# A change to a kernel

A Trainium2 kernel in raw Bass. Each change is traced through the code before it is run; then its result is given, and at the end why.

## The inputs

From the reference program:

~~~python
D_MODEL = 1024
BATCH = 1
SEQ = 256
DEPTH = 2
N_MIXERS = 4
N_MEM = 256
EPS = 1e-6
NEG = -1e30
D_FF = ((8 * D_MODEL // 3 + 255) // 256) * 256
POOL_WINDOWS = (2, 4, 8, 16)
POOL_GROUP = D_MODEL // len(POOL_WINDOWS)
NSA_HEADS = 16
NSA_KV_HEADS = 4
NSA_HEAD_DIM = D_MODEL // NSA_HEADS
NSA_CMP_BLOCK = 32
NSA_CMP_STRIDE = 16
NSA_SEL_BLOCK = 64
NSA_N_SELECT = 16
NSA_WINDOW = 512
NSA_CMP_HIDDEN = 4 * NSA_HEAD_DIM
NSA_Q_BLOCK = 64
NSA_KV_WIDTH = NSA_KV_HEADS * NSA_HEAD_DIM
NSA_FORCE = 1e4
NSA_IN_WIDTH = D_MODEL + 6 * NSA_KV_WIDTH + 3 * NSA_HEADS
GLA_HEADS = 4
GLA_DK = D_MODEL // 2 // GLA_HEADS
GLA_DV = D_MODEL // GLA_HEADS
GLA_GATE_RANK = 16
GLA_TAU = 16.0
GLA_CHUNK = 64
GLA_IN_WIDTH = 2 * GLA_HEADS * GLA_DK + 2 * GLA_HEADS * GLA_DV + GLA_GATE_RANK
CONV_WIDTH = 31
XATTN_HEADS = 4
XATTN_HEAD_DIM = D_MODEL // XATTN_HEADS
F32 = jnp.float32
DEPTH_2 = 1
HEAD_DIM = 64
DIFF_HEADS = 4
DIFF_V_DIM = 2 * HEAD_DIM
DSA_HEADS = 4
DSA_LATENT = 128
def setup_inputs(seed=0):
    out = dict(first_inputs(seed))
    for name, value in second_inputs(seed + 1).items():
        if name != "x":
            out[name + "_2"] = value
    return out
def setup_inputs(seed=0):
    import zlib
    import numpy as np
    out = dict(_drawn_inputs(seed))
    spreads = {}
    factors = {'ffn1_norm': 3.989,
     'mix_norm': 3.039,
     'xattn_norm': 8.0,
     'mem_norm': 8.0,
     'ffn2_norm': 5.268,
     'pool_b': 2.711,
     'norm_mix_2': 4.531,
     'gate_b_2': 8.0,
     'diff_lambda_2': 6.101,
     'diff_subln_2': 8.0,
     'dsa_kv_norm_2': 8.0,
     'norm_mlp_2': 3.582}
    for name, (base, spread) in spreads.items():
        noise = np.random.default_rng([zlib.crc32(name.encode()), seed]).standard_normal(out[name].shape)
        drawn = base * np.exp(spread * noise) if base else spread * noise
        out[name] = __import__('jax').numpy.asarray(drawn.astype(out[name].dtype))
    for name, factor in factors.items():
        out[name] = (out[name] * factor).astype(out[name].dtype)
    return out
~~~

## The kernel

This version passes the check below. Parts that the changes do not touch are left out, as marked.

~~~python
import math
from contextlib import ExitStack
import numpy as np
import concourse.bass as bass
from concourse import mybir
F32 = mybir.dt.float32
F32R = mybir.dt.float32r
ALU = mybir.AluOpType
ACT = mybir.ActivationFunctionType
AX = mybir.AxisListType.X
P = 128
D = 1024
S = 256
# ... lines 14 to 20 left out
SLOTS = 4
SLAB = 2048
NSA_H, NSA_G, NSA_R, NSA_DH = 16, 4, 4, 64
N_CMP, CMP_BLOCK, CMP_STRIDE, CMP_HID = 15, 32, 16, 256
# ... lines 25 to 32 left out
def constant_table():
# ... lines 34 to 39 left out
    n = np.arange(N_CMP)
    for t in range(T):
        end = n * CMP_STRIDE + CMP_BLOCK - 1
        c[:, C_CMP + 16 * t:C_CMP + 16 * t + N_CMP] = np.where(end[None, :] <= 128 * t + q, 0.0, NEG)
# ... lines 44 to 64 left out
    def next(self, slot):
        self.n[slot] += 1
        return self.n[slot]
# ... lines 68 to 70 left out
    def next(self, k=1):
        self.n += k
        return self.n
def build(nc, A, out):
    ds = bass.ds
    with ExitStack() as ctx:
        def sb(name, shape, dt=F32):
            return ctx.enter_context(nc.sbuf_tensor(name, shape, dt))
        def sem(name):
            return ctx.enter_context(nc.semaphore(name))
        raw = sb("raw", [P, SLOTS, SLAB])
        whi = sb("whi", [P, SLOTS, SLAB], F32R)
# ... lines 83 to 88 left out
        hT_hi = sb("hT_hi", [P, 4, S], F32R)
        hT_lo = sb("hT_lo", [P, 4, S], F32R)
        gain = sb("gain", [P, 2, D])
        cst = sb("cst", [P, C_HOT])
        area = sb("area", [P, 14000])
        zero = sb("zero", [P, 512], F32R)
        small = sb("small", [P, 64])
        ps = ctx.enter_context(nc.psum_tensor("ps", [P, 8, 512], F32))
        ident = cst[:, C_IDENT:C_IDENT + 128]
        ssq, rstd = small[:, 0:2], small[:, 4:6]
        minus_half = small[:, 6:8]
        nmx, den, rec = small[:, 8:14], small[:, 14:20], small[:, 20:26]
        landed = [sem(f"landed{s}") for s in range(SLOTS)]
        hi_ready = [sem(f"hi_ready{s}") for s in range(SLOTS)]
        lo_ready = [sem(f"lo_ready{s}") for s in range(SLOTS)]
        consumed = [sem(f"consumed{s}") for s in range(SLOTS)]
# ... lines 105 to 110 stand in the diff
        squared, rstd_made, cols_normed, rows_normed = (sem(n) for n in ("squared", "rstd_made", "cols_normed", "rows_normed"))
        rows_turned, aT_hi_made, aT_made = sem("rows_turned"), sem("aT_hi_made"), sem("aT_made")
        pool_step, dve_step = sem("pool_step"), sem("dve_step")
        act_evac, dve_evac = sem("act_evac"), sem("dve_evac")
        gate_half, silu_made, hid_made = sem("gate_half"), sem("silu_made"), sem("hid_made")
        hid_turned, hT_hi_made, hT_made = sem("hid_turned"), sem("hT_hi_made"), sem("hT_made")
        scored, maxed, exped, weighed = sem("scored"), sem("maxed"), sem("exped"), sem("weighed")
        probs_turned, probs_kept, pv_done = sem("probs_turned"), sem("probs_kept"), sem("pv_done")
        o_hi, o_kept = sem("o_hi"), sem("o_kept")
        cmp_scored, cmp_centred, cmp_exped, cmp_weighed = (sem(f"cmp_{n}") for n in ("scored", "centred", "exped", "weighed"))
        cmp_turned, cmp_kept = sem("cmp_turned"), sem("cmp_kept")
        cmp_hid_turned, cmp_hid_kept = sem("cmp_hid_turned"), sem("cmp_hid_kept")
        pos_in, w2_in, gelu_made, cmp_made = (sem(n) for n in ("pos_in", "w2_in", "gelu_made", "cmp_made"))
        cond_in, cond_made = sem("cond_in"), sem("cond_made")
        ada_landed, ada_used, ada_row, ada_out = sem("ada_landed"), sem("ada_used"), sem("ada_row"), [sem(f"ada_out{b}") for b in range(4)]
        ada_in, ada_summed, ada_ready, mod_kept = sem("ada_in"), sem("ada_summed"), sem("ada_ready"), sem("mod_kept")
        x_weighed, lam_made = sem("x_weighed"), sem("lam_made")
        hot_in, dist_made, dist_out, skew_in = (sem(n) for n in ("hot_in", "dist_made", "dist_out", "skew_in"))
        lam_summed, row_in, gate_b_in, bias_turned = (sem(n) for n in ("lam_summed", "row_in", "gate_b_in", "bias_turned"))
        summed, powered, index_scored, lat_kept = (sem(n) for n in ("summed", "powered", "index_scored", "lat_kept"))
        branch_done, branch_kept, mask_row = sem("branch_done"), sem("branch_kept"), sem("mask_row")
        stored, relu_made, index_read = sem("stored"), sem("relu_made"), sem("index_read")
        bias_kept, masked, lat_done, kvT_made = sem("bias_kept"), sem("masked"), sem("lat_done"), sem("kvT_made")
        lat_squared, yT_kept = sem("lat_squared"), sem("yT_kept")
# ... lines 135 to 150 left out
        vs = area[:, 8192:8704].rearrange("p (t n) -> p t n", t=T)
        vw = area[:, 8704:9216].rearrange("p (t n) -> p t n", t=T)
        gates = area[:, 9216:9312].rearrange("p (t n) -> p t n", t=T)
        blk = area[:, 9344:11264].rearrange("p (v j g n) -> p v j g n", v=2, j=16, g=4)
        nsaP = [area[:, 9344 + 2048 * b:11392 + 2048 * b].rearrange("p (r n) -> p r n", r=4) for b in range(2)]
        nsaPc = [a.rearrange("p (r n) -> p r n", r=4) for a in (area[:, 13440:13952], hsf[:, 512:1024])]
        cmpP = hsf[:, 0:512].rearrange("p (t h n) -> p t h n", t=T, h=NSA_H)[:, :, :, 0:N_CMP]
# ... lines 158 to 164 stand in the diff
        kcT = spare[:, 0:60]
        vcmp = spare[0:15, 64:320]
        aTf_hi = aT_hi[:, :, :].rearrange("p k s -> p (k s)")
        aTf_lo = aT_lo[:, :, :].rearrange("p k s -> p (k s)")
        yT = area[:, 0:2048].rearrange("p (k s) -> p k s", k=KD)
        yTf = area[:, 0:2048]
        mod = area[:, 0:3072]
# ... lines 172 to 230 left out
        def twice(slot):
            return (whi[:, slot, :].rearrange("p (g a n) -> p g a n", a=2, n=64),
# ... lines 233 to 450 left out
            def enter():
                if stages.n:
                    pool.wait_ge(stage_act, stages.n)
                    pool.wait_ge(stage_dve, stages.n)
                stages.next()
# ... lines 456 to 607 left out
        def _(act):
            stages, steps, uses, done = Count(), Count(), Uses(), Uses()
            c_sq, c_turned, c_ffn = Count(), Count(), Count()
            units, groups = Count(), Count()
            def enter(updates_x=False):
                if stages.n:
                    act.wait_ge(stage_dve, stages.n)
                    act.wait_ge(stage_act, stages.n)
                stages.next()
                fresh[0] = updates_x
                x_updates.next(int(updates_x))
# ... lines 619 to 634 left out
            def chunks(count, evac, doubled=(), transfers=(), after=None, within=None):
                for c in range(count):
                    if c + 1 == count and within:
                        split(2 * (count % 2))
                        within[1]()
                        split(2 * (count % 2) + 1)
                    elif c + 1 == count:
                        next_slabs(2 * (count % 2))
                    if c + 1 < count:
                        for s in range(2):
                            split(2 * ((c + 1) % 2) + s, doubled=c + 1 in doubled,
                                  transfers=dict(transfers).get(c + 1, 2))
                    pair = 2 * (c % 2)
                    done.next(pair)
                    act.wait_ge(consumed[pair + 1], done.next(pair + 1))
                    evac(c, half_of_banks(chunk_no.n)).then_inc(act_evac, 1)
                    chunk_no.next()
                    if after:
                        after(c)
            chunk_no = Count()
# ... lines 655 to 657 left out
            def turned(banks, some=range(4)):
                for b in some:
                    at = banks[b]
                    act.wait_ge(rows_turned, c_turned.next())
                    t, k = b // 2, 4 * (b % 2)
                    act.activation(aT_hi[:, k:k + 4, t * P:(t + 1) * P],
                                   ps[:, at, :].rearrange("p (k n) -> p k n", k=4), ACT.Copy).then_inc(aT_hi_made, 1)
            class Act:
# ... lines 666 to 697 left out
                def kv(self, l):
                    enter()
                    def evac(c, b):
# ... lines 701 to 710 left out
                    chunks(4, evac, after=square_rows)
                    leave()
                def ffn(self, w_in, w_out, mem=False, last=False):
# ... lines 714 to 724 left out
                    def second_half(i):
                        act.wait_ge(hid_turned, fb + i + 1)
                        act.activation(hT_hi[:, 0:2, :], ps[:, 6, :], ACT.Copy).then_inc(hT_hi_made, 1)
# ... lines 728 to 756 left out
                    act.activation(hT_hi[:, 2:4, 0:P], hid[:, 0], ACT.Copy).then_inc(tail_hi, 1)
                    split(0)
                    act.wait_ge(hid_turned, fb + rounds)
                    act.activation(hT_hi[:, 2:4, P:S], hid[:, 1], ACT.Copy).then_inc(hT_hi_made, 1)
# ... lines 761 to 794 left out
                def pool(self):
                    enter(updates_x=True)
                    split(2)
                    for b in range(4):
                        act.wait_ge(rows_turned, c_turned.next())
                        act.activation(aT_hi[:, 2 * b:2 * b + 2, :], ps[:, b, :], ACT.Copy).then_inc(aT_hi_made, 1)
                    done.next(2)
                    leave()
                def query(self, l):
                    enter()
                    def evac(c, b):
# ... lines 806 to 808 left out
                    def keep_q(c):
                        if c == 0:
                            act.wait_ge(q_turned, l + 1)
                            act.activation(qT[:, 0:2, :], ps[:, half_of_banks(chunk_no.n - 1), :], ACT.Copy, scale=1.0 / 16)\
                               .then_inc(q_kept, 1)
                    chunks(2, evac, after=keep_q, within=(None, lambda: [self.cross_exps(u) for u in range(4)]))
# ... lines 815 to 822 left out
                def cross(self, l):
                    enter()
                    of_values = half_of_banks(chunk_no.n - 1)
# ... lines 826 to 849 left out
                def project(self, w, gated=False, part=None):
# ... lines 851 to 861 left out
                    chunk_no.next(2)
                    act.drain().then_inc(act_evac, 2)
                    leave()
                def nsa_inputs(self):
                    enter()
                    def evac(c, b):
                        if c in (1, 2):
                            return act.activation(qT[:, 4 * c - 4:4 * c - 2, :], ps[:, b, :], ACT.Copy, scale=0.125)
                        if c in (3, 4):
                            return act.drain()
                        if c in (5, 6):
                            return act.activation((ksT, kwT)[c - 5][:, 0:2, :], ps[:, b, :], ACT.Copy)
                        if c == 0:
                            return act.activation(area[:, 8192:9216].rearrange("p (v t n) -> p t v n", v=2, t=2)[:, 0],
# ... lines 876 to 887 stand in the diff
                        if v == 0:
# ... lines 889 to 895 stand in the diff
                    act.wait_ge(cmp_made, 1)
                    act.activation(kcT, ps[:, 2, 0:60], ACT.Copy)
                    act.wait_ge(cmp_made, 2)
                    act.activation(vcmp, ps[0:15, 3, 0:256], ACT.Copy)
                    leave()
                def nsa_attend(self):
                    enter()
# ... lines 903 to 922 left out
                    def keep_cmp(gi):
# ... lines 924 to 926 left out
                        act.activation(nsaPc[gi % 2][0:N_CMP], ps[0:N_CMP, 6, :].rearrange("p (r q) -> p r q", r=4), ACT.Copy)\
# ... lines 928 to 946 left out
                def wide_inputs(self):
                    enter()
                    def evac(c, b):
# ... lines 950 to 958 left out
                        at = slice(512 * max(c - 1, 0), 512 * max(c - 1, 0) + 512)
                        act.wait_ge(dve_evac, chunk_no.n + 1)
# ... lines 961 to 973 left out
                    chunks(10, evac, transfers=[(1, 6)], after=rectify)
# ... lines 975 to 1013 left out
                def sparse_inputs(self):
                    enter()
                    def evac(c, b):
# ... lines 1017 to 1021 left out
                    def keep_result(c):
                        if c == 0:
                            act.wait_ge(act_evac, chunk_no.n)
# ... lines 1025 to 1032 left out
                    chunks(3, evac, after=keep_result, within=(None, lambda: [self.sparse_exps(u) for u in range(4)]))
# ... lines 1034 to 1039 left out
                def sparse(self):
                    enter()
                    mobas, dsas = Count(), Count()
                    of_moba = half_of_banks(chunk_no.n - 1)
# ... lines 1044 to 1061 left out
                    def out_hi():
                        t = dsas.n - 1
                        act.wait_ge(branch_done, 2 + t)
                        act.activation(aT_hi[:, 4:6, t * P:(t + 1) * P], ps[:, of_moba + 1, 0:256].rearrange("p (k q) -> p k q", k=2),
                                       ACT.Copy).then_inc(aT_hi_made, 1)
                    for u in range(16):
# ... lines 1068 to 1074 left out
                        if u == 13:
                            act.activation(aTf_hi[:, 0:1024], yTf[:, 0:1024], ACT.Copy).then_inc(aT_hi_made, 1)
# ... lines 1077 to 1079 left out
                    act.activation(aT_hi[:, 6:8, :], ps[:, of_moba, :].rearrange("p (k q) -> p k q", k=2), ACT.Copy).then_inc(aT_hi_made, 1)
# ... lines 1081 to 1089 left out
                def mlp(self):
# ... lines 1091 to 1119 left out
                    act.activation(hT_hi[:, :, 0:P], hid[:, 0], ACT.Copy).then_inc(tail_hi, 1)
                    act.wait_ge(hid_turned, fb + rounds)
                    act.activation(hT_hi[:, :, P:S], hid[:, 1], ACT.Copy).then_inc(hT_hi_made, 1)
# ... lines 1123 to 1130 left out
                def mlp_turned(self, i, fb):
                    act.wait_ge(hid_turned, fb + i + 1)
                    act.activation(hT_hi[:, :, :], ps[:, 6:8, :], ACT.Copy).then_inc(hT_hi_made, 1)
            program(Act())
        @block.vector
        def _(dve):
            stages, steps, uses, done = Count(), Count(), Uses(), Uses()
            c_turned, c_ffn = Count(), Count()
            units, groups, chunk_no = Count(), Count(), Count()
            def enter():
                if stages.n:
                    dve.wait_ge(stage_dve, stages.n)
                    dve.wait_ge(stage_act, stages.n)
                stages.next()
# ... lines 1145 to 1156 left out
            def split(slot, n=None, doubled=False):
# ... lines 1158 to 1160 left out
                if doubled:
                    hi, of = twice(slot)
                    lo = wlo[:, slot, :].rearrange("p (g a n) -> p g a n", a=2, n=64)
                else:
                    hi, of, lo = whi[:, slot, :], raw[:, slot, :], wlo[:, slot, :]
                dve.tensor_tensor(lo, of, hi, ALU.subtract).then_inc(lo_ready[slot], 1)
            def chunks(count, evac, doubled=(), after=None, within=None, inner=None):
                for c in range(count):
                    if c + 1 == count and within:
                        split(2 * (count % 2))
                        within[0]()
                        split(2 * (count % 2) + 1)
                        within[1]()
                    elif c + 1 == count:
                        next_slabs(2 * (count % 2))
                    if c + 1 < count:
                        for s in range(2):
                            split(2 * ((c + 1) % 2) + s, doubled=c + 1 in doubled)
                    if inner:
                        inner(c)
                    pair = 2 * (c % 2)
                    done.next(pair)
                    dve.wait_ge(consumed[pair + 1], done.next(pair + 1))
                    evac(c, half_of_banks(chunk_no.n)).then_inc(dve_evac, 1)
                    chunk_no.next()
                    if after:
                        after(c)
# ... lines 1188 to 1190 left out
            def lower(b, dst_hi, dst_lo, src):
                dve.wait_ge(aT_hi_made, c_turned.next())
                dve.tensor_tensor(dst_lo, src, dst_hi, ALU.subtract).then_inc(aT_made, 1)
# ... lines 1194 to 1211 left out
            class Dve:
# ... lines 1213 to 1267 left out
                def kv(self, l):
                    enter()
                    def evac(c, b):
# ... lines 1271 to 1277 left out
                def ffn(self, w_in, w_out, mem=False, last=False):
# ... lines 1279 to 1288 left out
                    def second_half(i):
                        dve.wait_ge(hT_hi_made, fb + i + 1)
                        dve.tensor_tensor(hT_lo[:, 0:2, :], ps[:, 6, :].rearrange("p (k n) -> p k n", k=2),
                                          hT_hi[:, 0:2, :], ALU.subtract).then_inc(hT_made, 1)
# ... lines 1293 to 1338 left out
                    dve.tensor_tensor(hT_lo[:, 2:4, 0:P], hid[:, 0], hT_hi[:, 2:4, 0:P], ALU.subtract).then_inc(tail_made, 1)
                    split(0)
                    dve.wait_ge(hT_hi_made, fb + rounds)
                    dve.tensor_tensor(hT_lo[:, 2:4, P:S], hid[:, 1], hT_hi[:, 2:4, P:S], ALU.subtract).then_inc(hT_made, 1)
# ... lines 1343 to 1369 left out
                def head(self):
                    stages.next()
                    dve.wait_ge(mod_kept, 4)
                    for t in range(T):
                        dve.wait_ge(rstd_made, 20 + 2 * (t + 1))
                        for c, done_with in enumerate((cols_normed, rows_normed)):
                            half = slice(512 * c, 512 * c + 512)
# ... lines 1377 to 1387 left out
                def pool(self):
# ... lines 1389 to 1394 left out
                    for b in range(4):
                        at = (slice(None), slice(2 * b, 2 * b + 2), slice(None))
# ... lines 1397 to 1408 left out
                def query(self, l):
                    enter()
                    def evac(c, b):
# ... lines 1412 to 1415 left out
                    def keep_q(c):
                        if c == 0:
                            dve.wait_ge(q_turned, l + 1)
                            dve.tensor_scalar(qT[:, 2:4, :], ps[:, half_of_banks(chunk_no.n - 1) + 1, :].rearrange("p (k n) -> p k n", k=2),
                                              1.0 / 16, None, ALU.mult).then_inc(q_kept, 1)
                    chunks(2, evac, after=keep_q, within=(lambda: [self.cross_top(u) for u in range(4)],
# ... lines 1422 to 1431 left out
                def cross(self, l):
                    enter()
                    of_values = half_of_banks(chunk_no.n - 1)
                    def out_lo(h):
                        dve.wait_ge(o_hi, groups.n + h + 1)
                        dve.tensor_tensor(aT_lo[:, 2 * h:2 * h + 2, :], ps[:, of_values + h % 2, :].rearrange("p (k n) -> p k n", k=2),
                                          aT_hi[:, 2 * h:2 * h + 2, :], ALU.subtract).then_inc(o_kept, 1)
# ... lines 1439 to 1447 left out
                def project(self, w, gated=False, part=None):
# ... lines 1449 to 1461 left out
                    banks = [half_of_banks(chunk_no.n + c) for c in range(2)]
# ... lines 1463 to 1470 left out
                    add(0, 1).then_inc(dve_evac, 1)
# ... lines 1472 to 1476 left out
                    def add_second(n=done.n[3]):
                        dve.wait_ge(consumed[3], n)
                        add(1, 1).then_inc(x_half, 1)
                        dve.drain().then_inc(dve_evac, 1)
# ... lines 1481 to 1485 left out
                    chunk_no.next(2)
                    leave()
                def nsa_inputs(self):
                    enter()
                    def evac(c, b):
# ... lines 1491 to 1493 left out
                        if c in (3, 4):
# ... lines 1495 to 1497 left out
                            for g in range(4):
                                for a in range(2):
                                    half = slice(64 * a, 64 * a + 64)
                                    src = ps[half, b + g // 2, 256 * (g % 2) + a:256 * (g % 2) + a + 255]
                                    win = bass.AP(src.tensor, src.offset, [list(src.ap[0]), [2, 16], [16, N_CMP]])
                                    last = dve.tensor_tensor(blk[half, v, :, g, :], win,
                                                             posT[half, 16 * v:16 * v + 16].unsqueeze(2)
                                                             .to_broadcast([64, 16, N_CMP]), ALU.add)
                            return last
                        if c in (5, 6):
                            return dve.tensor_copy((ksT, kwT)[c - 5][:, 2:4, :], ps[:, b + 1, :])
                        if c == 0:
# ... lines 1510 to 1524 stand in the diff
                        done.next(2 * v)
# ... lines 1526 to 1532 stand in the diff
                    enter()
                    def top(u):
                        U, t, b = units.n + u, u // 4 % 2, 2 * (u % 4)
                        w = P * (t + 1)
                        dve.wait_ge(scored, U + 1)
                        if u >= 4:
                            dve.wait_ge(probs_turned, U - 3)
# ... lines 1540 to 1554 left out
                    def out_lo(gi):
                        g, t = gi // 2, gi % 2
                        dve.wait_ge(o_hi, groups.n + gi + 1)
                        at = (slice(None), slice(2 * g, 2 * g + 2), slice(t * P, (t + 1) * P))
                        dve.tensor_tensor(aT_lo[at], ps[:, 7, 0:256].rearrange("p (j q) -> p j q", j=2),
                                          aT_hi[at], ALU.subtract).then_inc(o_kept, 1)
                    def centre_cmp():
                        mask = cst[:, C_CMP:C_CMP + 32].rearrange("p (t n) -> p t n", t=T)[:, :, 0:N_CMP]
                        dve.wait_ge(cmp_scored, 2)
                        for par in range(2):
                            scores = ps[:, 6 + par, 0:256].rearrange("p (t h n) -> p t h n", t=T, h=NSA_H // 2)[:, :, :, 0:N_CMP]
                            step(dve.tensor_tensor(cmpP[:, :, par::2, :], scores,
                                                   mask.unsqueeze(2).to_broadcast([P, T, NSA_H // 2, N_CMP]), ALU.add))
                        step(dve.tensor_reduce(cmp_max, cmpP, AX.X, ALU.max))
                        dve.tensor_tensor(cmpP, cmpP, cmp_max.unsqueeze(3).to_broadcast(every), ALU.subtract)\
# ... lines 1570 to 1576 left out
                    every = [P, T, NSA_H, N_CMP]
# ... lines 1578 to 1593 left out
                def wide_inputs(self):
                    enter()
                    def evac(c, b):
# ... lines 1597 to 1612 left out
                    def choose(c):
                        if c == 1:
                            dve.wait_ge(lam_made, 1)
                            step(dve.tensor_tensor(neg_lam, lam2[:, 1:2], lam2[:, 0:1], ALU.subtract))
# ... lines 1617 to 1634 left out
                    chunks(10, evac, after=choose)
# ... lines 1636 to 1692 left out
                def sparse_inputs(self):
# ... lines 1694 to 1697 left out
                    def evac(c, b):
                        if c == 0:
                            dve.wait_ge(act_evac, chunk_no.n + 1)
# ... lines 1701 to 1722 left out
                    def keep_keys(c):
                        if c == 1:
                            dve.wait_ge(branch_kept, 3)
                            dve.tensor_copy(kvT, ps[:, half_of_banks(chunk_no.n + 1), 0:S]).then_inc(kvT_made, 1)
# ... lines 1727 to 1747 left out
                def sparse(self):
# ... lines 1749 to 1761 left out
                    dve.wait_ge(aT_hi_made, c_turned.next())
                    dve.tensor_tensor(aTf_lo[:, 0:1024], yTf[:, 0:1024], aTf_hi[:, 0:1024], ALU.subtract).then_inc(aT_made, 1)
# ... lines 1764 to 1795 left out
                def mlp(self):
# ... lines 1797 to 1820 left out
                    dve.tensor_tensor(hT_lo[:, :, 0:P], hid[:, 0], hT_hi[:, :, 0:P], ALU.subtract).then_inc(tail_made, 1)
                    dve.wait_ge(hT_hi_made, fb + rounds)
                    dve.tensor_tensor(hT_lo[:, :, P:S], hid[:, 1], hT_hi[:, :, P:S], ALU.subtract).then_inc(hT_made, 1)
# ... lines 1824 to 1844 left out
                def mlp_turned(self, i, fb):
                    dve.wait_ge(hT_hi_made, fb + i + 1)
                    dve.tensor_tensor(hT_lo[:, :, :], ps[:, 6:8, :].rearrange("p b (k n) -> p (b k) n", k=2), hT_hi[:, :, :],
                                      ALU.subtract).then_inc(hT_made, 1)
            program(Dve())
        @block.tensor
        def _(pe):
            stages, uses = Count(), Uses()
            c_turned, c_ffn = Count(), Count()
            units, groups, chunk_no, tails = Count(), Count(), Count(), Count()
            def enter():
                if stages.n:
                    pe.wait_ge(stage_act, stages.n)
                    pe.wait_ge(stage_dve, stages.n)
                stages.next()
            def parts(o, lh, ll, rh, rl, start, stop):
                pe.matmul(o, lh, rl, start=start, stop=False, skip_group_check=True)
                pe.matmul(o, ll, rh, start=False, stop=False, skip_group_check=True)
                return pe.matmul(o, lh, rh, start=False, stop=stop, skip_group_check=True)
            def chunk(pair, n, outs, ready=None, between=None, rows_from=None, half=None):
                before = chunk_no.next() - 2
                if before >= 0:
                    pe.wait_ge(act_evac, before)
                    pe.wait_ge(dve_evac, before)
                slabs = [uses.next(pair + s) for s in range(2)]
                for j, (kind, *a, o) in enumerate(outs):
                    for k in range(KD):
# ... lines 1872 to 1876 left out
                        if rows_from is not None and r == 0:
                            pe.wait_ge(aT_made, rows_from + 2 * j + s + 1)
# ... lines 1879 to 1918 left out
            class Pe:
# ... lines 1920 to 1945 left out
                def kv(self, l):
                    if l == 0:
                        enter()
                    else:
                        pe.wait_ge(aT_made, c_turned.n)
# ... lines 1951 to 1957 left out
                def ffn(self, w_in, w_out, mem=False, last=False):
# ... lines 1959 to 1980 left out
                    def up_first():
                        for s, t in ((0, 0), (1, 0), (0, 1), (1, 1)) if ahead else ((0, 0), (0, 1), (1, 0), (1, 1)):
                            pe.wait_ge(aT_made, rows_ready + 2 * t + s + 1)
# ... lines 1984 to 1993 left out
                    def down_tile(t, slot, k0, stop):
                        h, lw = (w[:, slot, :].rearrange("p (k c n) -> p k c n", k=2, c=2) for w in (whi, wlo))
                        tok = slice(t * P, (t + 1) * P)
                        for c in range(2):
                            for k in range(2):
                                last = parts(ps[:, 2 * t + c, :], hT_hi[:, k0 + k, tok], hT_lo[:, k0 + k, tok],
# ... lines 2000 to 2009 left out
                    pe.wait_ge(act_evac, chunk_no.n)
                    pe.wait_ge(dve_evac, chunk_no.n)
# ... lines 2012 to 2048 left out
                    if mem:
                        turn_rows(None, (4, 5, 6, 7), (3,))
                        c_turned.next(4)
# ... lines 2052 to 2055 left out
                def pool(self):
# ... lines 2057 to 2066 left out
                    pe.wait_ge(aT_made, c_turned.next(4))
                    pe.wait_ge(lo_ready[2], uses.next(2))
                    h, lw = (w[:, 2, :].rearrange("p (k n) -> p k n", n=256) for w in (whi, wlo))
                    for t in range(T):
                        tok = slice(t * P, (t + 1) * P)
                        for g in range(4):
                            o = ps[:, 4 + 2 * t + g // 2, 256 * (g % 2):256 * (g % 2) + 256]
                            for k in range(2 * g, 2 * g + 2):
                                last = parts(o, aT_hi[:, k, tok], aT_lo[:, k, tok], h[:, k, :], lw[:, k, :],
                                             k % 2 == 0, k % 2 == 1)
                        last.then_inc(consumed[2] if t else half_done, 1)
                def query(self, l):
                    stages.next()
                    b = bank()
                    chunk(0, 512, rows(b), between={(0, 4): self.turn_later}, rows_from=c_turned.n - 4)
                    def turn_queries():
                        pe.wait_ge(act_evac, chunk_no.n - 1)
                        pe.wait_ge(dve_evac, chunk_no.n - 1)
# ... lines 2085 to 2102 left out
                def cross(self, l):
                    stages.next()
                    of_values = half_of_banks(chunk_no.n - 1)
# ... lines 2106 to 2125 left out
                    pe.wait_ge(act_evac, chunk_no.n)
                    pe.wait_ge(dve_evac, chunk_no.n)
# ... lines 2128 to 2138 left out
                def project(self, w, gated=False, part=None):
                    stages.next()
                    if gated:
# ... lines 2142 to 2151 left out
                        c_turned.next(4)
                        self.later = second
                    def sums():
                        pe.wait_ge(dve_evac, chunk_no.n - 1)
                        for n, at in enumerate((6, 7, 4, 5)):
                            sum_parts(n, at)
                    if gated:
                        chunk(0, 512, rows(bank()), between={(0, 4): self.turn_later}, rows_from=c_turned.n - 4)
# ... lines 2160 to 2162 left out
                def nsa_inputs(self):
                    stages.next()
                    chunk(0, 512, rows(bank()), between={(0, 4): self.turn_later}, rows_from=c_turned.n - 4)
                    for c in range(6):
                        b = bank()
                        if c == 2:
                            pe.wait_ge(pos_in, 16)
                            pe.wait_ge(dve_evac, chunk_no.n - 1)
                            pe.transpose(ps[:, b + 2, 0:32], pos_rows, ident[0:32, 0:32])
                        chunk(2 - 2 * (c % 2), 512, turned(b))
# ... lines 2173 to 2194 stand in the diff
                    pe.wait_ge(cmp_hid_kept, 1)
                    for h in range(2):
                        last = pe.matmul(ps[:, 2, 0:60], w2k[:, h, :], hidT[:, 0, h, :], start=h == 0, stop=h == 1)
                    last.then_inc(cmp_made, 1)
                    pe.wait_ge(cmp_hid_kept, 2)
                    for g in range(4):
                        for h in range(2):
                            last = pe.matmul(ps[0:N_CMP, 3, 64 * g:64 * g + 64], hidT[:, 1, h, N_CMP * g:N_CMP * g + N_CMP],
                                             w2v[:, h, :], start=h == 0, stop=h == 1)
                    last.then_inc(cmp_made, 1)
                def nsa_attend(self):
                    enter()
                    def score_pair(p):
# ... lines 2208 to 2211 left out
                        for c, keys in ((0, ksT), (w, kwT)):
                            for e in range(2):
                                half = slice(64 * e, 64 * e + 64)
# ... lines 2215 to 2226 left out
                    def values(gi):
# ... lines 2228 to 2232 left out
                        terms = [(vcmp[:, 64 * g:64 * g + 64], nsaPc[gi % 2][0:N_CMP])]
# ... lines 2234 to 2242 left out
                    def turn_cmp(gi):
# ... lines 2244 to 2247 left out
                        for r in range(4):
                            last = pe.transpose(ps[0:N_CMP, 6, P * r:P * r + P], cmpP[:, t, 4 * g + r, :], ident)
                        last.then_inc(cmp_turned, 1)
                    score_pair(0)
                    for t in range(T):
                        for h in range(NSA_H):
                            half, c = slice(64 * (h % 2), 64 * (h % 2) + 64), 16 * (NSA_H // 2 * t + h // 2)
                            last = pe.matmul(ps[:, 6 + h % 2, c:c + N_CMP], qT[half, h // 2, t * P:(t + 1) * P],
                                             kcT[half, N_CMP * (h // 4):N_CMP * (h // 4) + N_CMP], start=True, stop=True)
# ... lines 2257 to 2273 left out
                def wide_inputs(self):
                    stages.next()
                    pe.wait_ge(mod_kept, 6)
                    def index_scores(t):
                        w = P * (t + 1)
                        for h in range(8):
                            r = slice(32 * (h % 4), 32 * (h % 4) + 32)
# ... lines 2281 to 2284 left out
                    for c in range(10):
# ... lines 2286 to 2290 left out
                        else:
                            chunk(2 * (c % 2), 512, turned(b) if c in (7, 8) else rows(b),
                                  between=None if c else {(0, 4): self.turn_later}, rows_from=None if c else c_turned.n - 4)
                        if c == 2:
                            pe.wait_ge(act_evac, chunk_no.n - 1)
                            pe.wait_ge(dve_evac, chunk_no.n - 1)
# ... lines 2297 to 2309 left out
                def diff(self):
                    enter()
                    def score(u):
# ... lines 2313 to 2315 left out
                        for j in range(2):
                            half = slice(64 * j, 64 * j + 64)
# ... lines 2318 to 2348 left out
                def sparse_inputs(self):
# ... lines 2350 to 2360 left out
                    def turn_keys():
                        pe.wait_ge(act_evac, chunk_no.n - 1)
                        pe.wait_ge(dve_evac, chunk_no.n - 1)
# ... lines 2364 to 2367 left out
                    def first_scores():
                        pe.wait_ge(act_evac, chunk_no.n - 1)
                        pe.wait_ge(dve_evac, chunk_no.n - 1)
# ... lines 2371 to 2389 left out
                def sparse(self):
# ... lines 2391 to 2401 left out
                    def values(u):
# ... lines 2403 to 2414 left out
                        if t:
                            pe.wait_ge(aT_made, c_turned.n + 1)
# ... lines 2417 to 2425 left out
                    for u in range(16):
                        turn(u)
                        if u == 0:
                            pe.wait_ge(act_evac, chunk_no.n)
                            pe.wait_ge(dve_evac, chunk_no.n)
# ... lines 2431 to 2439 left out
                def merge(self):
                    stages.next()
                    pe.wait_ge(maxed, units.n)
                    for br in range(3):
                        if br < 2:
                            pe.wait_ge(aT_made, c_turned.next((3, 1)[br]))
# ... lines 2446 to 2463 left out
                def mlp(self):
# ... lines 2465 to 2486 left out
                    def up_first():
                        for s, t in ((0, 0), (1, 0), (0, 1), (1, 1)) if ahead else ((0, 0), (0, 1), (1, 0), (1, 1)):
                            pe.wait_ge(aT_made, rows_ready + 2 * t + s + 1)
# ... lines 2490 to 2570 left out
~~~

## The check

Each version is built for the chip and then run in the instruction-level simulator with its race detector on. The run must end, and the outputs must be finite and agree with the reference within bounds. A version can fail by a data race, a semaphore race, a deadlock, NaN or inf, wrong values, a read of memory that it has not written, or a refusal by the build. The simulator fills memory that was never written with NaN and refuses most reads of bytes that still belong to an earlier tile. The race detector takes semaphore waits and drains, with what follows from them, as order. Queue order serves between TensorE's matmuls and transposes, except in the row-tile case below; on another engine it does not order a compute instruction's write after an earlier compute instruction's read, whatever the distance. It also counts as data races, when nothing orders them, two engines on one PSUM bank and 32-partition quadrant, reads included; two matmuls from different row tiles of one tiling mode into one bank and quadrant; and two Pool instructions in which different Q7 cores both read or both write the same 16 partitions, the cores being counted from each operand's start partition. A wait on an engine's compute instruction covers its earlier compute instructions. Most reads of SBUF or PSUM bytes last written under another tensor's name are refused, padding included.

## Change 1, to the kernel above

~~~diff
--- before.py
+++ after.py
@@ -105,6 +105,7 @@
         stage_act, stage_dve = sem("stage_act"), sem("stage_dve")
         x_half = sem("x_half")
         q_turned, q_kept, merged = (sem(n) for n in ("q_turned", "q_kept", "merged"))
+        blk_hi, blk_lo = (sem(n) for n in ("blk_hi", "blk_lo"))
         half_done, tail_turned, tail_hi, tail_made = (sem(n) for n in ("half_done", "tail_turned", "tail_hi", "tail_made"))
         x_in, mem_in, const_in, gain_in = sem("x_in"), [sem(f"mem_in{l}") for l in range(2)], sem("const_in"), [sem(f"gain_in{b}") for b in range(2)]
         zero_made, mix_in = sem("zero_made"), sem("mix_in")
@@ -158,7 +159,7 @@
         cmp_max, cmp_rec = (spare[:, c:c + 32].rearrange("p (t h) -> p t h", t=T) for c in (320, 352))
         pos_rows, posT = hsf[0:32, 0:128], hsf[:, 128:160]
         hidT = hsf[:, 160:400].rearrange("p (v h n) -> p v h n", v=2, h=2)
-        cmp_pieces = ((0, 900 + P), (900 + P, 1920 - 900 - P))
+        first_hi, first_lo = (a[:, :, :].rearrange("p k s -> p (k s)") for a in (hT_hi, hT_lo))
         hid_rows = [xnf[0:4 * N_CMP, 256 * v:256 * v + 256] for v in range(2)]
         w2k = hsf[:, 400:656].rearrange("p (h n) -> p h n", h=2)
         w2v = hsf[:, 656:784].rearrange("p (h n) -> p h n", h=2)
@@ -876,12 +877,15 @@
                                                   ps[:, b, :].rearrange("p (v n) -> p v n", v=2), ACT.Copy)
                         return act.activation(gates[:, :, :], ps[:, b:b + 2, 0:48],
                                               ACT.Sigmoid)
-                    chunks(8, evac, range(3, 7))
+                    def split_first(c):
+                        if c == 4:
+                            act.wait_ge(dve_evac, chunk_no.n - 1)
+                            act.activation(first_hi[:, 0:960], area[:, 9344:10304], ACT.Copy).then_inc(blk_hi, 1)
+                    chunks(8, evac, range(3, 7), after=split_first)
                     leave()
                 def nsa_compress(self):
                     enter()
-                    for c, n in cmp_pieces:
-                        act.activation(aTf_hi[:, c:c + n], area[:, 9344 + c:9344 + c + n], ACT.Copy).then_inc(aT_hi_made, 1)
+                    act.activation(aTf_hi[:, 960:1920], area[:, 10304:11264], ACT.Copy).then_inc(aT_hi_made, 1)
                     split(2)
                     split(3)
                     for v in range(2):
@@ -889,7 +893,7 @@
                             split(0)
                         done.next(2 * v)
                         act.wait_ge(consumed[2 * v + 1], done.next(2 * v + 1))
-                        act.activation(hid_rows[v], ps[0:4 * N_CMP, v, 0:CMP_HID],
+                        act.activation(hid_rows[v], ps[0:4 * N_CMP, 4 + v, 0:CMP_HID],
                                        ACT.Gelu_apprx_tanh).then_inc(gelu_made, 1)
                         if v == 0:
                             split(1)
@@ -1510,15 +1514,18 @@
                             return dve.tensor_copy(area[:, 8192:9216].rearrange("p (v t n) -> p t v n", v=2, t=2)[:, 1],
                                                    ps[:, b + 1, :].rearrange("p (v n) -> p v n", v=2))
                         return dve.drain()
-                    chunks(8, evac, range(3, 7))
+                    def split_first(c):
+                        if c == 5:
+                            dve.wait_ge(blk_hi, 1)
+                            dve.tensor_tensor(first_lo[:, 0:960], area[:, 9344:10304], first_hi[:, 0:960], ALU.subtract)\
+                               .then_inc(blk_lo, 1)
+                    chunks(8, evac, range(3, 7), after=split_first)
                     leave()
                 def nsa_compress(self):
                     enter()
                     dve.tensor_scalar(gates[:, 0, 0:48:3], gates[:, 0, 0:48:3], cst[:, C_VIS:C_VIS + 1], None, ALU.mult)
-                    for c, n in cmp_pieces:
-                        dve.wait_ge(aT_hi_made, c_turned.next())
-                        dve.tensor_tensor(aTf_lo[:, c:c + n], area[:, 9344 + c:9344 + c + n], aTf_hi[:, c:c + n],
-                                          ALU.subtract).then_inc(aT_made, 1)
+                    dve.wait_ge(aT_hi_made, c_turned.next())
+                    dve.tensor_tensor(aTf_lo[:, 960:1920], area[:, 10304:11264], aTf_hi[:, 960:1920], ALU.subtract).then_inc(aT_made, 1)
                     for s in (2, 3, 0, 1):
                         split(s)
                     for v in range(2):
@@ -1526,7 +1533,7 @@
                         done.next(2 * v + 1)
                     for v in range(2):
                         dve.wait_ge(cmp_hid_turned, v + 1)
-                        dve.tensor_copy(hidT[:, v], ps[:, 4 + v, 0:P].rearrange("p (h n) -> p h n", h=2)[:, :, 0:4 * N_CMP])\
+                        dve.tensor_copy(hidT[:, v], ps[:, v, 0:P].rearrange("p (h n) -> p h n", h=2)[:, :, 0:4 * N_CMP])\
                            .then_inc(cmp_hid_kept, 1)
                     leave()
                 def nsa_attend(self):
@@ -2173,22 +2180,30 @@
                     b = bank()
                     chunk(2, 48, [("N", t, 0, 256, ps[:, b + t, 0:256]) for t in range(T)])
                 def nsa_compress(self):
-                    enter()
+                    stages.next()
+                    pe.wait_ge(blk_lo, 1)
+                    pe.wait_ge(act_evac, chunk_no.n - 1)
+                    pe.wait_ge(dve_evac, chunk_no.n - 1)
                     for v in range(2):
-                        pe.wait_ge(aT_made, c_turned.next())
+                        if v:
+                            pe.wait_ge(aT_made, c_turned.next())
+                        hi, lo = ((first_hi, first_lo), (aTf_hi, aTf_lo))[v]
                         for s in range(2):
                             pe.wait_ge(lo_ready[2 * v + s], uses.next(2 * v + s))
                         for j in range(16):
                             s, c = 2 * v + j // 8, CMP_HID * (j % 8)
-                            r = slice(960 * v + 60 * j, 960 * v + 60 * j + P)
-                            last = parts(ps[:, v, 0:CMP_HID], aTf_hi[:, r], aTf_lo[:, r], whi[:, s, c:c + CMP_HID],
+                            n = P if v else min(P, 1024 - 60 * j)
+                            r = slice(960 * v + 60 * j, 960 * v + 60 * j + n)
+                            last = parts(ps[0:n, 4 + v, 0:CMP_HID], hi[:, r], lo[:, r], whi[:, s, c:c + CMP_HID],
                                          wlo[:, s, c:c + CMP_HID], j == 0, j == 15)
                             if j % 8 == 7:
                                 last.then_inc(consumed[s], 1)
+                    pe.wait_ge(act_evac, chunk_no.n)
+                    pe.wait_ge(dve_evac, chunk_no.n)
                     for v in range(2):
                         pe.wait_ge(gelu_made, v + 1)
                         for h in range(2):
-                            last = pe.transpose(ps[:, 4 + v, 64 * h:64 * h + 60], hid_rows[v][:, P * h:P * h + P],
+                            last = pe.transpose(ps[:, v, 64 * h:64 * h + 60], hid_rows[v][:, P * h:P * h + P],
                                                 ident[0:60, 0:60])
                         last.then_inc(cmp_hid_turned, 1)
                     pe.wait_ge(w2_in, 48)
~~~

### Trace

1. Hunks in order.
 - Semaphores `blk_hi`, `blk_lo` are added.
 - `cmp_pieces` goes; `first_hi`, `first_lo` become flat 1024-column views of `hT_hi`, `hT_lo`.
 - ACT `nsa_inputs`: an `after` hook at c=4 copies area 9344:10304 into `first_hi[:, 0:960]`.
 - ACT `nsa_compress`: one piece, 960:1920, in place of two; gelu reads bank 4+v instead of v.
 - DVE `nsa_inputs`: a hook at c=5 makes `first_lo[:, 0:960]`.
 - DVE `nsa_compress`: one `aT_made` piece; `hidT` copied from bank v instead of 4+v.
 - PE `nsa_compress`: `enter()` becomes `stages.next()` plus `blk_lo` and evacuation waits at n-1. v=0 reads `first_*`, the output is `ps[0:n, 4 + v]`, then come waits at n, with transposes into bank v.

2. Is the slice 9344:10304 the v=0 block? `blk` is area 9344:11264, 1920 columns shaped (v=2, j=16, g=4, n=15), so one v is 16·60 = 960. v=0 is 9344:10304, v=1 is 10304:11264. DVE writes it in `if c in (3, 4)`; the line setting v is left out, and c=3 giving v=0 fits the two trips.

3. Does ACT copy before DVE has written? In `chunks`, `chunk_no.next()` precedes `after(c)`. With base B, at c=4 the count is B+5, and the wait is `dve_evac >= B+4`, which means DVE evacuations c=0..3 are complete. The increment rides on the last of the eight adds, and a wait on it covers the earlier ones. The c=4 adds that may run meanwhile write 10304 onward. Closed by `act.wait_ge(dve_evac, chunk_no.n - 1)`.

4. Does DVE read its own adds unordered at c=5? The Trainium skill (VectorE page) warns that same-engine read-after-write is not safe by queue order. Here `dve.wait_ge(blk_hi, 1)` follows an ACT copy that had waited on the DVE increment, so both `area` and `first_hi` are ordered. The opcode and the F32R output match the former `aTf_lo` subtract.

5. Can these waits form a cycle? ACT at c=4 has already split chunk 5's slabs and evacuated chunk 4, and waits for DVE c=3. DVE c=3 needs slabs ACT split at its c=3 and `consumed` from PE. DVE at c=5 needs ACT's c=4 hook. PE's chunks need evacuations two back. Every arrow points backward, so there is no cycle. Both semaphores are incremented once and waited at 1; the stage's other absolute counts, such as `cmp_made` 1 and 2, show that it is run once.

6. Are `hT_hi` and `hT_lo` free in `nsa_inputs`? Printed writers are the ffn and mlp sections, and readers are PE down matmuls and DVE subtracts. ACT and DVE passed `enter()`, which orders the two engines' earlier work, and each waited on `consumed` from chunks PE issued after the ffn. PE matmuls complete in order, so old reads are over. No printed attention line writes hT afterwards.

7. Do the v=0 reads stay in bounds and written? j=0: 0:128. j=7: 420:548. j=14: 840:968, n = min(128, 184) = 128. j=15: 900:1024, n = min(128, 124) = 124. Columns 960:1024 are k=3, positions 192:256, left by an earlier ffn through `hT_hi[:, 2:4, P:S]` and its lo counterpart, under the same tensor name. Row m takes column 60j+m, so those columns reach rows 60 and above only; gelu reads `ps[0:4 * N_CMP]`, rows 0..59, whose columns end at 959. The stale data is discarded.

8. Is M=124 on the last step harmful to accumulation? j=0 starts with 128 rows and the final step adds to rows 0:124. All four quadrants were set by the start matmul; the last step adds on rows 0..123. Rows 124..127 lack one term and are never read. 124 partitions lie within the 128-row limit.

9. v=1 reads `aTf` at 960+60j: first 960:1088, last 1860:1988 of 2048, as before. New values are 960:1920, and the tail feeds discarded rows. ACT's copy follows its `enter()` and its `consumed[3]` wait for chunk 7, so PE's reads of aT are over. Counts: ACT raises `aT_hi_made` once, DVE takes `c_turned.next()` once and raises `aT_made` once, PE takes one at v=1. All drop from two to one together.

10. What did PE lose with `enter()`? The operands: `first_*` are covered by `blk_lo`, weights by `lo_ready`, `hid_rows` by `gelu_made`, w2 by `w2_in`. Slots: chunks 0..7 use pairs 0,2,0,2,0,2,0,2, and `next_slabs(0)` during the last chunk prepares slots 0 and 1. v=0 therefore needs no compress-stage split, and ACT's `split(2)`, `split(3)` serve v=1. `consumed` counts keep their order on PE.

11. What about PSUM? PE has issued 8 chunks, n = B+8. The waits at B+7 mean chunk 6 is evacuated by both engines, while chunk 7 may still be read by ACT (`ps[:, b:b + 2, 0:48]`). Are banks 4 and 5 in chunk 6's half? `half_of_banks` is left out. Indirect evidence: `project` writes its sums to 6,7,4,5 after `dve_evac` n-1. If that follows both chunks, its first chunk sits in half 4. The printed stages `kv`, `query` and `project` advance by 4, 2 and 2, so even offsets share that half. Chunks 0,2,4,6 of this stage would use half 4 and chunk 7 half 0. The bank swap in the diff fits this too. The program order is unseen, so this stays a remainder, not a fault shown.

12. After v=1, waits at n close chunk 7's banks before transposes into 0 and 1, and banks 2 and 3 come later still. During overlap: gelu reads 4 while PE writes 5; DVE reads 0 while PE writes 1; gelu on 5 while PE transposes into 0. Distinct banks each time, and the Trainium skill (PSUM page) allows different banks at once.

13. Later overwriting: `nsaP` reuses area 9344 in `nsa_attend`, behind `enter()` on the engines, after the compress-stage copy and subtract. The first-half copy and subtract are earlier still. No printed line still names `cmp_pieces`.

14. Weighing: no printed line gives a fault. The riskiest new access is PE's early write into banks 4 and 5 while chunk 7 is being evacuated, closed by the waits on `act_evac` and `dve_evac` at `chunk_no.n - 1` provided chunk 7 lies in banks 0 to 3. Were that parity the other way, a PSUM race would come first. The forecast is a pass.

Verdict before the run: it passes the check (chance of passing: 83 in 100).

### Result

The version passed the check.

## Why change 1 passed

A near version failed with a data race:

~~~text
PsumBankConflict: PSUM bank conflict (core 0): PE WRITE(ps) and the earlier Activation READ(ps) both use PSUM bank 0, partitions 0-31, and nothing orders them: the earlier instruction is Activation instruction #331 and engine PE is only synchronized with Activation instructions through #330.
Prior Instruction I-1861 : ACT Activation wait:S[consumed3]>=13 out=[dt.float32@area_set+9216:[[14000, 128], [1, 96]]] in=[dt.float32@ps_set:[[4096, 128], [512, 2], [1, 48]], 0, 1, 0] func=ActivationFunctionType.Sigmoid  update:S[act_evac]++1
[cut]
~~~

From that version to this one:

~~~diff
--- before.py
+++ after.py
@@ -894,5 +894,5 @@
                         done.next(2 * v)
                         act.wait_ge(consumed[2 * v + 1], done.next(2 * v + 1))
-                        act.activation(hid_rows[v], ps[0:4 * N_CMP, v, 0:CMP_HID],
+                        act.activation(hid_rows[v], ps[0:4 * N_CMP, 4 + v, 0:CMP_HID],
                                        ACT.Gelu_apprx_tanh).then_inc(gelu_made, 1)
                         if v == 0:
@@ -1534,5 +1534,5 @@
                     for v in range(2):
                         dve.wait_ge(cmp_hid_turned, v + 1)
-                        dve.tensor_copy(hidT[:, v], ps[:, 4 + v, 0:P].rearrange("p (h n) -> p h n", h=2)[:, :, 0:4 * N_CMP])\
+                        dve.tensor_copy(hidT[:, v], ps[:, v, 0:P].rearrange("p (h n) -> p h n", h=2)[:, :, 0:4 * N_CMP])\
                            .then_inc(cmp_hid_kept, 1)
                     leave()
@@ -2195,5 +2195,5 @@
                             n = P if v else min(P, 1024 - 60 * j)
                             r = slice(960 * v + 60 * j, 960 * v + 60 * j + n)
-                            last = parts(ps[0:n, v, 0:CMP_HID], hi[:, r], lo[:, r], whi[:, s, c:c + CMP_HID],
+                            last = parts(ps[0:n, 4 + v, 0:CMP_HID], hi[:, r], lo[:, r], whi[:, s, c:c + CMP_HID],
                                          wlo[:, s, c:c + CMP_HID], j == 0, j == 15)
                             if j % 8 == 7:
@@ -2204,5 +2204,5 @@
                         pe.wait_ge(gelu_made, v + 1)
                         for h in range(2):
-                            last = pe.transpose(ps[:, 4 + v, 64 * h:64 * h + 60], hid_rows[v][:, P * h:P * h + P],
+                            last = pe.transpose(ps[:, v, 64 * h:64 * h + 60], hid_rows[v][:, P * h:P * h + P],
                                                 ident[0:60, 0:60])
                         last.then_inc(cmp_hid_turned, 1)
~~~

The riskiest place is the start of PE's `nsa_compress`. `enter()` is gone, so the first matmuls can run while the last input chunk is still being evacuated. PE has issued that chunk, and its waits on `act_evac` and `dve_evac` at `chunk_no.n - 1` cover only the chunk before it.

ACT's last evacuation, the Sigmoid over `ps[:, b:b + 2, 0:48]`, may therefore still be reading. The near version's message prints that read at offset 0 with a step of 512 elements and a count of 2: banks 0 and 1. It is I-1861, Activation instruction #331, and PE is synchronized only through #330.

The near version wrote `ps[0:n, v, 0:CMP_HID]`, bank 0 for v=0: a PE write beside an unordered ACT read in one bank and quadrant. The message does not print the PE instruction; the changed matmul line is the likely one.

This version writes `ps[0:n, 4 + v, 0:CMP_HID]`, banks 4 and 5. In this stage PE writes bank v only through the transposes, after it waits for both evacuations at `chunk_no.n`. The gelu read and the `hidT` copy moved with them.

The deciding rule is in the check and the message, and the PSUM page says the same: two engines on one bank and 32-partition quadrant need an order.

On a chip. No chip run of this version is shown, and a pass in the simulator leaves that open.

The trace in hindsight. Steps 11 and 12 decided it: the unfinished last chunk against banks 4 and 5, then the waits at `chunk_no.n` before the transposes.



Step 11 inferred the chunk's half from `project`, because `half_of_banks` is left out. The message settles that doubt: the Sigmoid reads banks 0 and 1. Steps 2, 6 and 11 rested partly on left-out lines (the value of v, uses of hT, the program order).

Recounted: 9344 + 960 = 10304; the last v=0 step has min(128, 1024 − 900) = 124 rows, ending at column 1024; the last v=1 read ends at 1860 + 128 = 1988.

To carry over. When a stage's full entry wait is replaced by evacuation waits one chunk short, find which PSUM banks the unfinished chunk's evacuation still reads, and check that the early matmuls write other banks until the full wait.
